# A change to a kernel

A Trainium2 kernel in Tile for eight cores. Each change is traced through the code before it is run; then its result is given, and at the end why.

## The inputs

From the reference program:

~~~python
D_MODEL = 1024
BATCH = 1
SEQ = 512
DEPTH = 2
N_A_LAYERS = DEPTH // 2
N_B_LAYERS = DEPTH - N_A_LAYERS
D_FF = 256 * ((8 * D_MODEL // 3 + 255) // 256)
CONV_WIDTH = 3
HEAD_DIM = 64
N_HEADS = D_MODEL // (2 * HEAD_DIM)
Q_BLOCK = 128
EPS = 1e-6
LAMBDA_STD = 0.1
kernel_name = "yoco_shortconv_diffattn_macaron"
_drawn_inputs = setup_float32
def setup_float32(seed: int = 0) -> dict:
    key = jax.random.key(0)
    ks = jax.random.split(key, 20)
    f32 = jnp.float32
    nrm = lambda k, shape, fan_in: jax.random.normal(k, shape, f32) * (fan_in ** -0.5)
    return {
        "x": jax.random.normal(ks[0], (BATCH, SEQ, D_MODEL), f32),
        "g_norm": 1.0 + 0.02 * jax.random.normal(ks[1], (DEPTH, 6, D_MODEL), f32),
        "w_ffn_gate": nrm(ks[2], (DEPTH, 2, D_MODEL, D_FF), D_MODEL),
        "w_ffn_up": nrm(ks[3], (DEPTH, 2, D_MODEL, D_FF), D_MODEL),
        "w_ffn_down": nrm(ks[4], (DEPTH, 2, D_FF, D_MODEL), D_FF),
        "w_conv_in": nrm(ks[5], (N_A_LAYERS, D_MODEL, 3 * D_MODEL), D_MODEL),
        "w_conv": nrm(ks[6], (N_A_LAYERS, CONV_WIDTH, D_MODEL), CONV_WIDTH),
        "w_conv_out": nrm(ks[7], (N_A_LAYERS, D_MODEL, D_MODEL), D_MODEL),
        "g_kv": 1.0 + 0.02 * jax.random.normal(ks[8], (D_MODEL,), f32),
        "w_kv": nrm(ks[9], (D_MODEL, 2 * D_MODEL), D_MODEL),
        "w_q": nrm(ks[10], (N_B_LAYERS, D_MODEL, D_MODEL), D_MODEL),
        "lambda_q1": LAMBDA_STD * jax.random.normal(ks[11], (N_B_LAYERS, HEAD_DIM), f32),
        "lambda_k1": LAMBDA_STD * jax.random.normal(ks[12], (N_B_LAYERS, HEAD_DIM), f32),
        "lambda_q2": LAMBDA_STD * jax.random.normal(ks[13], (N_B_LAYERS, HEAD_DIM), f32),
        "lambda_k2": LAMBDA_STD * jax.random.normal(ks[14], (N_B_LAYERS, HEAD_DIM), f32),
        "g_subln": 1.0 + 0.02 * jax.random.normal(ks[15], (N_B_LAYERS, 2 * HEAD_DIM), f32),
        "w_o": nrm(ks[16], (N_B_LAYERS, D_MODEL, D_MODEL), D_MODEL),
    }
def setup_float32(seed=0):
    import zlib
    import numpy as np
    out = dict(_drawn_inputs(seed))
    spreads = {}
    factors = {'g_kv': 3.571, 'lambda_k2': 2.741, 'g_subln': 5.225}
    for name, (base, spread) in spreads.items():
        noise = np.random.default_rng([zlib.crc32(name.encode()), seed]).standard_normal(out[name].shape)
        drawn = base * np.exp(spread * noise) if base else spread * noise
        out[name] = __import__('jax').numpy.asarray(drawn.astype(out[name].dtype))
    for name, factor in factors.items():
        out[name] = (out[name] * factor).astype(out[name].dtype)
    return out
def setup_inputs():
    return {k: jnp.asarray(v).astype(jnp.bfloat16) for k, v in setup_float32(0).items()}
~~~

## The kernel

This version passes the check below. Parts that the changes do not touch are left out, as marked.

~~~python
import math
import concourse.bass as bass
from concourse import masks, mybir
BF = mybir.dt.bfloat16
F32 = mybir.dt.float32
ACT = mybir.ActivationFunctionType
ALU = mybir.AluOpType
AX = mybir.AxisListType
NCORES = 8
S = 512
D = 1024
KB = D // 128
FFC = 352
FFP = 384
NCH = 4
CT = S // NCH
OT = CT // NCORES
EPS = 1e-6
LAMBDA_INIT = 0.8 - 0.6 * math.exp(-0.3 * 1)
NEG = -1e30
CORES = ("core_a", "core_b", "hbm")
def input_shard_spec():
    return {
        "w_ffn_gate": (None, None, None, CORES),
        "w_ffn_up": (None, None, None, CORES),
        "w_ffn_down": (None, None, CORES, None),
        "w_conv_out": (None, CORES, None),
        "w_q": (None, None, CORES),
        "w_o": (None, CORES, None),
        "w_conv": (None, None, CORES),
    }
AFTER = {"PE": 0.20, "DVE": 0.14, "ACT": 0.15, "POOL": 0.15, "SP": 0.0, "DMA": 0.4}
class Slot:
    def __init__(self, tag, make):
        self.tag, self.make, self.tile, self.users = tag, make, None, 0
    def __getitem__(self, key):
        return self.tile[key]
class Op:
    __slots__ = ("eng", "dur", "fn", "deps", "prio", "seq", "takes", "uses", "start", "end", "lag", "earliest", "sem")
class Plan:
    def __init__(self, capacity):
        self.ops, self.capacity = [], capacity
        self.writer, self.readers = {}, {}
    def op(self, eng, dur, fn, reads=(), writes=(), prio=0.0, after=(), lag=0.0):
        o = Op()
        o.eng, o.dur, o.fn, o.prio, o.seq = eng, dur, fn, prio, len(self.ops)
        o.lag, o.start, o.end, o.earliest = lag, None, None, 0.0
        deps = {id(d): d for d in after}
        o.takes, o.uses = [], []
        for v in (*reads, *writes):
            if isinstance(v, Slot) and v not in o.uses:
                o.uses.append(v)
                if not v.users:
                    o.takes.append(v)
                v.users += 1
        for v in reads:
            if v in self.writer:
                deps[id(self.writer[v])] = self.writer[v]
            self.readers.setdefault(v, []).append(o)
        for v in writes:
            if v in self.writer and self.writer[v] is not o:
                deps[id(self.writer[v])] = self.writer[v]
            for r in self.readers.pop(v, ()):
                if r is not o:
                    deps[id(r)] = r
            self.writer[v] = o
        o.deps = list(deps.values())
        self.ops.append(o)
        return o
    def schedule(self):
# ... lines 71 to 74 left out
        for o in self.ops:
            waits[o] = len(o.deps)
            for d in o.deps:
                users.setdefault(d, []).append(o)
# ... lines 79 to 83 left out
        while remaining:
            progress = False
            for eng, todo in cand.items():
# ... lines 87 to 117 left out
                for u in users.get(o, ()):
                    waits[u] -= 1
                    if not waits[u]:
                        t = u.earliest
                        for d in u.deps:
# ... lines 123 to 129 left out
            times += [t for todo in cand.values() for t, _ in todo if t > now + 1e-9]
            if not times:
                print([(o.seq,o.eng,o.prio,[v.tag for v in o.uses],[d.seq for d in o.deps if d.end is None]) for o in self.ops if o.end is None][:12])
                print(free, [(e, [(o.prio, [v.tag for v in o.takes]) for _, o in t]) for e, t in cand.items()])
            assert times, "the plan cannot run"
            now = min(times)
# ... lines 136 to 138 left out
        self.makespan = max(clock.values())
        return order
def kernel(tc, ins, outs):
    nc = tc.nc
    out = outs[0]
    groups = [list(range(NCORES))]
    x_in = ins["x"][0]
    CAP = {"gu": 4, "dn": 3, "st": 1, "part": 3, "hid": 3, "sg": 2, "gs": 2, "f": 3, "sq": 3, "r": 4, "h": 4,
           "hk": 3, "cs": 2, "z": 2, "bz": 2, "p": 2, "a": 2, "aT": 2, "sm": 4, "osq": 2, "ors": 2, "on": 2, "vT": 2,
           "junk": 2, "xn": 2, "ft": 2}
    plan = Plan(CAP)
    with (
        tc.sbuf_pool(name="const", bufs=1) as cp,
        tc.sbuf_pool(name="work", bufs=1) as wp,
        tc.psum_pool(name="ps", bufs=1) as pp,
    ):
        pid = nc.sync.partition_id()
        def slot(tag, shape, dt, name):
            pool = pp if tag in ("gu", "dn", "st") else wp
            return Slot(tag, lambda: pool.tile(shape, dt, name=name, tag=tag, bufs=CAP[tag]))
        def const(shape, dt, name):
            return cp.tile(shape, dt, name=name)
        def pe(n, cols=128):
            return n * max(cols / 1.95, 25.0) / 1000
        def act(n, sbuf=False, ptr=False):
            return ((n + (112 if sbuf else 61)) / 1.2 + (95 if ptr else 0)) / 1000
        def dve(n):
            return (n + 66) / 0.96 / 1000
        def pool_tt(n):
            return 0.18 + n * 1.8 / 1000
        nc.scalar.preload_act_table_set("natural_log_exp_and_others")
        epst = const([128, 1], F32, "epst")
        nc.vector.memset(epst[:], EPS)
        tiny = const([128, 1], F32, "tiny")
        nc.vector.memset(tiny[:], 2.0 ** -64)
        nl64 = const([128, 1], F32, "nl64")
        nc.vector.memset(nl64[:], -64.0 * math.log(2.0))
        ones_d = const([128, 128], BF, "ones_d")
        nc.vector.memset(ones_d[:], 1.0 / D)
        ones_v = const([128, 128], BF, "ones_v")
        nc.vector.memset(ones_v[:], 1.0 / 128)
        prow = const([128, 128], BF, "prow")
        nc.vector.memset(prow[:], 0.0)
        cu = const([128, 2 + S], F32, "cu")
        nc.vector.memset(cu[:, 0:2], 0.0)
        qp = [const([128, 2, CT], BF, f"qp{c}") for c in range(NCH)]
        for c in range(NCH):
            nc.vector.memset(qp[c][:], 0.0)
        wg, wu, wd = [], [], []
        for f in range(4):
            wg.append(const([128, KB, FFP], BF, f"wg{f}"))
            wu.append(const([128, KB, FFP], BF, f"wu{f}"))
            wd.append(const([128, 3, D], BF, f"wd{f}"))
        xt = [const([128, D], BF, f"xt{c}") for c in range(NCH)]
        xown = const([NCH * OT, D], BF, "xown")
        lam_in = const([128, 4, 64], BF, "lam_in")
        wci = const([128, KB, 3, 128], BF, "wci")
        wco = const([128, D], BF, "wco")
        wkv = const([128, KB, 2, 128], BF, "wkv")
        wq = const([128, KB, 128], BF, "wq")
        wo = const([128, D], BF, "wo")
        gcol = const([128, 128], F32, "gcol")
        lprod = const([128, 2, 64], F32, "lprod")
        lsum = const([128, 2], F32, "lsum")
        lexp = const([128, 2], F32, "lexp")
        nlam = const([128, 1], F32, "nlam")
        rs_buf = [[const([128, NCORES, KB * OT], BF, f"rs{p}_{c}") for c in range(NCH)] for p in range(2)]
        ag_buf = [[const([128, NCORES, KB * OT], BF, f"ag{p}_{c}") for c in range(NCH)] for p in range(2)]
        kv_buf = [const([128, NCORES, KB * OT], BF, f"kv_{c}") for c in range(NCH)]
        h0 = [const([128, KB, CT], BF, f"h0_{c}") for c in range(NCH)]
        xres = [const([128, KB, OT], F32, f"xres{c}") for c in range(NCH)]
        kT = const([128, S], BF, "kT")
        vv = const([128, NCH, 128], BF, "vv")
        ident = const([128, 128], BF, "ident")
        cmask = const([128, 128], BF, "cmask")
        masks.make_identity(nc, ident[:])
        nc.gpsimd.dma_start(out=prow[0:96, :], in_=ins["g_norm"].rearrange("l i (b f) -> (l i b) f", f=128))
        nc.gpsimd.dma_start(out=prow[96:104, :], in_=ins["g_kv"].rearrange("(b f) -> b f", f=128))
        nc.gpsimd.dma_start(out=prow[104:107, :], in_=ins["w_conv"][0])
        nc.gpsimd.dma_start(out=prow[107:108, :], in_=ins["g_subln"][:, :])
        masks.make_causal_mask(nc, cmask[:], mask_val=NEG)
        for f in range(4):
            nc.gpsimd.memset(wg[f][:, :, FFC:FFP], 0.0)
            nc.gpsimd.memset(wu[f][:, :, FFC:FFP], 0.0)
            nc.gpsimd.memset(wd[f][96:128, 2, :], 0.0)
        recent = []
        def load(key, us, dst, src, inflight):
            box = {}
            def issue():
                d = nc.sync.dma_start(out=dst, in_=src)
                box["ins"] = d.ins
                if len(recent) >= inflight and inflight:
                    tc.add_manual_dep(d.ins, recent[-inflight].name,
                                      mybir.DependencyInfo(mybir.DependencyClass.Sync, mybir.DependencyReason.DATA),
                                      reason="pace the weight loads")
                recent.append(d.ins)
            after = []
            if inflight and len(loads) >= inflight:
                after = [loads[-inflight]]
            o = plan.op("SP", 0.4, issue, after=after)
            d = plan.op("DMA", us, None, reads=(), writes=(key,), after=(o,), lag=0.9)
            d_start_lag[id(o)] = 0.65
            o.lag = 0.65
            loads.append(d)
        loads, d_start_lag = [], {}
        def load_gu(f, inflight):
            l, i = divmod(f, 2)
            for k in range(0, KB, 4):
                for w, src in ((wg, "w_ffn_gate"), (wu, "w_ffn_up")):
                    load(("w", src, f, k), 1.09, w[f][:, k:k + 4, 0:FFC],
                         ins[src][l, i, k * 128:(k + 4) * 128, :].rearrange("(k p) f -> p k f", p=128), inflight)
        def load_d(f, inflight):
            l, i = divmod(f, 2)
            load(("wd", f, 0), 1.59, wd[f][:, 0:2, :],
                 ins["w_ffn_down"][l, i, 0:256, :].rearrange("(k p) d -> p k d", p=128), inflight)
            load(("wd", f, 2), 0.6, wd[f][0:96, 2, :], ins["w_ffn_down"][l, i, 256:352, :], inflight)
        load(("xt", 0), 0.76, xt[0][:], x_in[0:CT, :], 0)
        load_gu(0, 0)
        for c in range(1, NCH):
            load(("xt", c), 0.76, xt[c][:], x_in[c * CT:(c + 1) * CT, :], 0)
        load_d(0, 0)
        for c in range(NCH):
            load(("xown", c), 0.1, xown[c * OT:(c + 1) * OT, :], x_in[bass.ds(pid * OT + c * CT, OT), :], 0)
        for j in (1, 2, 0):
            load(("wci", j), 1.46, wci[:, :, j, :],
                 ins["w_conv_in"][0].rearrange("(k p) n -> p k n", p=128)[:, :, bass.ds(pid * 128 + j * D, 128)], 3)
        load(("wco",), 0.76, wco[:], ins["w_conv_out"][0], 3)
        load_gu(1, 3)
        load_d(1, 3)
        load_gu(2, 3)
        load_d(2, 3)
        for j in range(2):
            load(("wkv", j), 1.46, wkv[:, :, j, :],
                 ins["w_kv"].rearrange("(k p) n -> p k n", p=128)[:, :, bass.ds(pid * 128 + j * D, 128)], 3)
        load(("wq",), 1.46, wq[:], ins["w_q"][0].rearrange("(k p) n -> p k n", p=128), 3)
        load(("wo",), 0.76, wo[:], ins["w_o"][0], 3)
        for j, n in enumerate(("lambda_q1", "lambda_k1", "lambda_q2", "lambda_k2")):
            load(("lam", j), 0.1, lam_in[:, j, :], ins[n][0].partition_broadcast(128), 3)
        load_gu(3, 3)
        load_d(3, 3)
        gps = slot("gu", [128, 128], BF, "gps")
        plan.op("PE", 0.1, lambda: nc.tensor.transpose(gps[:], prow[:], ident[:]), writes=(gps,)).earliest = 3.5
        def gcols():
            nc.vector.tensor_copy(gcol[:], gps[:])
            for i in (1, 5, 7, 11):
                nc.vector.tensor_scalar(out=gcol[:, i * 8:i * 8 + 8], in0=gcol[:, i * 8:i * 8 + 8],
                                        scalar1=0.5, scalar2=None, op0=ALU.mult)
            nc.vector.tensor_scalar(out=gcol[:, 107:108], in0=gcol[:, 107:108],
                                    scalar1=1.0 - LAMBDA_INIT, scalar2=None, op0=ALU.mult)
        plan.op("DVE", 0.9, gcols, reads=(gps,), writes=("gcol",))
        def gain(idx, n=OT):
            return gcol[:, idx * 8:idx * 8 + 8].unsqueeze(2).to_broadcast([128, KB, n])
        def emit_lambda(prio):
            lv = lam_in[:].rearrange("p (a b) f -> p a b f", a=2)
            def first():
                nc.vector.tensor_tensor(out=lprod[:], in0=lv[:, :, 0, :], in1=lv[:, :, 1, :], op=ALU.mult)
                nc.vector.tensor_reduce(out=lsum[:], in_=lprod[:], axis=AX.X, op=ALU.add)
            def last():
                nc.vector.tensor_tensor(out=nlam[:], in0=lexp[:, 1:2], in1=lexp[:, 0:1], op=ALU.subtract)
                nc.vector.tensor_scalar(out=nlam[:], in0=nlam[:], scalar1=-LAMBDA_INIT, scalar2=None, op0=ALU.add)
            plan.op("DVE", 0.5, first, reads=[("lam", j) for j in range(4)], writes=("lsum",), prio=prio)
            plan.op("ACT", 0.1, lambda: nc.scalar.activation(out=lexp[:], in_=lsum[:], func=ACT.Exp),
                    reads=("lsum",), writes=("lexp",), prio=prio)
            plan.op("DVE", 0.3, last, reads=("lexp",), writes=("nlam",), prio=prio)
# ... lines 303 to 305 left out
        with tc.collective(replica_groups=groups, shared_outs=shared, sems=n_sems) as cc:
            sem_iter = iter(cc.sems)
            def send(reads, key, dst, src, prio, **pattern):
                def issue():
                    sem = next(sem_iter)
                    inc = cc.remote_dma_broadcast_einops(dst, src(), remote_sem=sem, **pattern)
                    cc.wait_inc(sem, inc, acquire=[dst])
                o = plan.op("POOL", 0.08, issue, reads=reads, prio=prio, lag=0.2)
                plan.op("DMA", 0.73, None, reads=reads, writes=(key,), after=(o,), prio=prio)
            def prep(c, prio):
                junk = slot("junk", [128, D], BF, "junk")
                ss = slot("r", [128, OT], F32, "ss")
                xn = slot("xn", [128, D], BF, "xn")
                ps = slot("gu", [128, KB, CT], BF, "xtp")
                plan.op("ACT", 1.05, lambda: nc.scalar.activation(out=junk[:], in_=xt[c][:], func=ACT.Square,
                                                                  accum_out=ss[:, 0:1]),
                        reads=(("xt", c),), writes=(junk, ss), prio=prio)
                plan.op("ACT", 0.1, lambda: nc.scalar.activation(out=ss[:, 1:2], in_=ss[:, 0:1], func=ACT.Ln,
                                                                 scale=1.0 / D, bias=epst[:]), writes=(ss,), prio=prio)
                plan.op("ACT", 0.1, lambda: nc.scalar.activation(out=ss[:, 2:3], in_=ss[:, 1:2], func=ACT.Exp, scale=-0.5),
                        writes=(ss,), prio=prio)
                plan.op("DVE", 0.34, lambda: nc.vector.tensor_scalar(out=xn[:], in0=xt[c][:], scalar1=ss[:, 2:3],
                                                                     scalar2=None, op0=ALU.mult),
                        reads=(("xt", c), ss), writes=(xn,), prio=prio)
                def tr():
                    for k in range(KB):
                        nc.tensor.transpose(ps[:, k, :], xn[:, k * 128:(k + 1) * 128], ident[:])
                plan.op("PE", pe(8) * 1.5, tr, reads=(xn,), writes=(ps,), prio=prio)
                plan.op("DVE", dve(1024), lambda: nc.vector.tensor_tensor(out=h0[c][:], in0=ps[:], in1=gain(0, CT),
                                                                          op=ALU.mult),
                        reads=(ps, "gcol"), writes=(("ag", 0, c),), prio=prio)
            def prep_own(prio):
                ps = slot("gu", [128, KB, NCH * OT], BF, "xop")
                def tr():
                    for k in range(KB):
                        nc.tensor.transpose(ps[:, k, :], xown[:, k * 128:(k + 1) * 128], ident[:NCH * OT, :NCH * OT])
                plan.op("PE", pe(8, 64), tr, reads=[("xown", c) for c in range(NCH)], writes=(ps,), prio=prio)
                for c in range(NCH):
                    plan.op("DVE", dve(128), lambda c=c: nc.vector.tensor_copy(xres[c][:], ps[:, :, c * OT:(c + 1) * OT]),
                            reads=(ps,), writes=(("x", c),), prio=prio)
            def rhs_of(s, c, k):
                if s == 0:
                    return h0[c][:, k, :]
                return ag_buf[(s - 1) % 2][c][:, :, k * OT:(k + 1) * OT]
            def new_dn():
                return [slot("dn", [128, 4, CT], F32, f"dn{i}") for i in range(2)]
            def send_partial(s, c, dn, prio):
                part = slot("part", [128, NCORES, KB, OT], BF, "part")
                def evac(i):
                    pv = part[:].rearrange("p s m t -> p m s t")[:, 4 * i:4 * i + 4]
                    nc.scalar.copy(out=pv, in_=dn[i][:].rearrange("p m (s t) -> p m s t", s=NCORES))
                for i in range(2):
                    plan.op("ACT", act(512), lambda i=i: evac(i), reads=(dn[i],), writes=((part, i), part) if not i else ((part, i),),
                            prio=prio)
                send([(part, 0), (part, 1), part], ("rs", s, c), rs_buf[s % 2][c][:],
                     lambda: part[:].rearrange("p s m t -> p s (m t)"), prio, rearrange="R p S f -> S p R f")
            def out_proj(dn, i, w, rhs, nb):
                for m in range(4 * i, 4 * i + 4):
                    for b in range(nb):
                        nc.tensor.matmul(dn[i][:, m % 4, :], lhsT=w(b, m), rhs=rhs(b), start=b == 0, stop=b == nb - 1)
            def ffn(s, c, f, prio):
                hid = slot("hid", [128, 3, CT], BF, "hid")
                gate = slot("gu", [128, 3, CT], F32, "gate")
                up = slot("gu", [128, 3, CT], F32, "up")
                sg = slot("sg", [128, 3, CT], F32, "sg")
                gs = slot("gs", [128, 3, CT], F32, "gs")
                def mm(dst, w, b, ks):
                    for k in ks:
                        nc.tensor.matmul(dst[:, b, :], lhsT=w[:, k, b * 128:(b + 1) * 128], rhs=rhs_of(s, c, k),
                                         start=k == 0, stop=k == KB - 1)
                for dst, w, src in ((gate, wg[f], "w_ffn_gate"), (up, wu[f], "w_ffn_up")):
                    for b in range(3):
                        plan.op("PE", pe(8), lambda dst=dst, w=w, b=b: mm(dst, w, b, range(KB)),
                                reads=(("ag", s, c), ("w", src, f, 0), ("w", src, f, 4)),
                                writes=(dst, up), prio=prio)
                plan.op("ACT", act(384), lambda: nc.scalar.activation(out=sg[:], in_=gate[:], func=ACT.Exp, scale=-1.0),
                        reads=(gate,), writes=(sg,), prio=prio)
                plan.op("ACT", act(384, True, True), lambda: nc.scalar.activation(
                    out=sg[:], in_=sg[:], func=ACT.Ln, scale=2.0 ** -64, bias=tiny[:]), writes=(sg,), prio=prio)
                plan.op("ACT", act(384, True, True), lambda: nc.scalar.activation(
                    out=sg[:], in_=sg[:], func=ACT.Exp, scale=-1.0, bias=nl64[:]), writes=(sg,), prio=prio)
                plan.op("DVE", dve(384), lambda: nc.vector.tensor_tensor(out=gs[:], in0=gate[:], in1=sg[:], op=ALU.mult),
                        reads=(gate, sg), writes=(gs,), prio=prio)
                plan.op("DVE", dve(384), lambda: nc.vector.tensor_tensor(out=hid[:], in0=up[:], in1=gs[:], op=ALU.mult),
                        reads=(up, gs), writes=(hid,), prio=prio)
                dn = new_dn()
                for i in range(2):
                    plan.op("PE", pe(12), lambda i=i: out_proj(dn, i, lambda b, m: wd[f][:, b, m * 128:(m + 1) * 128],
                                                               lambda b: hid[:, b, :], 3),
                            reads=(hid, ("wd", f, 0), ("wd", f, 2)), writes=(dn[i],) if i else (dn[0], dn[1]), prio=prio)
                send_partial(s, c, dn, prio)
            def conv(s, c, prio):
# ... lines 398 to 401 left out
                bz = slot("bz", [128, CT], BF, "bz")
                def mm(dst, j):
                    for k in range(KB):
                        nc.tensor.matmul(dst(), lhsT=wci[:, k, j, :], rhs=rhs_of(s, c, k), start=k == 0, stop=k == KB - 1)
# ... lines 406 to 409 left out
                plan.op("DVE", dve(128), lambda: nc.vector.tensor_tensor(out=cu[:, 2 + o:2 + o + CT], in0=up[:], in1=cs[:],
                                                                         op=ALU.mult),
                        reads=(up, cs), writes=(("cu", c),), prio=prio)
                def tap(i):
                    src = cu[:, o + i:o + i + CT]
                    w = gcol[:, 104 + i:105 + i]
                    if i == 0:
                        nc.vector.tensor_scalar(out=z[:], in0=src, scalar1=w, scalar2=None, op0=ALU.mult)
                    else:
                        nc.vector.scalar_tensor_tensor(out=z[:], in0=src, scalar=w, in1=z[:], op0=ALU.mult, op1=ALU.add)
# ... lines 420 to 422 left out
                plan.op("DVE", dve(128), lambda: nc.vector.tensor_tensor(out=bz[:], in0=bc[:, 0, :], in1=z[:], op=ALU.mult),
                        reads=(bc, (bc, 0), z), writes=(bz,), prio=prio)
# ... lines 425 to 430 left out
            def kv(c, prio):
                ps = slot("gu", [128, 2, CT], F32, "kvp")
                vps = slot("gu", [128, CT], BF, "vps")
                vT = slot("vT", [128, CT], BF, "vT")
                def mm(j):
                    for k in range(KB):
                        nc.tensor.matmul(ps[:, j, :], lhsT=wkv[:, k, j, :], rhs=kv_buf[c][:, :, k * OT:(k + 1) * OT],
                                         start=k == 0, stop=k == KB - 1)
                plan.op("PE", pe(8), lambda: mm(1), reads=(("kvx", c), ("wkv", 1)), writes=(ps, vps), prio=prio)
                plan.op("PE", pe(8), lambda: mm(0), reads=(("kvx", c), ("wkv", 0)), writes=((ps, 0), ps), prio=prio)
                plan.op("DVE", dve(128), lambda: nc.vector.tensor_copy(vT[:], ps[:, 1, :]), reads=(ps,), writes=(vT,), prio=prio)
                plan.op("ACT", act(128), lambda: nc.scalar.copy(out=kT[:, c * CT:(c + 1) * CT], in_=ps[:, 0, :]),
                        reads=(ps, (ps, 0)), writes=(("k", c),), prio=prio)
                plan.op("PE", pe(1), lambda: nc.tensor.transpose(vps[:], vT[:], ident[:]), reads=(vT,), writes=(vps,), prio=prio)
                plan.op("DVE", dve(128), lambda: nc.vector.tensor_copy(vv[:, c, :], vps[:]), reads=(vps,), writes=(("v", c),),
                        prio=prio)
            def attn(s, c, prio):
                nk = (c + 1) * CT
                qps = slot("gu", [128, CT], F32, "qps")
                def mmq():
                    for k in range(KB):
                        nc.tensor.matmul(qps[:], lhsT=wq[:, k, :], rhs=rhs_of(s, c, k), start=k == 0, stop=k == KB - 1)
# ... lines 453 to 455 left out
                plan.op("DVE", dve(128), lambda: nc.vector.tensor_copy(qp[c][64:128, 1, :], qps[64:128, :]),
                        reads=(qps,), writes=(("q1", c),), prio=prio)
# ... lines 458 to 461 left out
                def scores(j):
                    if c:
                        nc.tensor.matmul(sc[j][:, 0:c * CT], lhsT=qp[c][:, j, :], rhs=kT[:, 0:c * CT], start=True, stop=True)
                    nc.tensor.matmul(sc[j][:, c * CT:nk], lhsT=qp[c][:, j, :], rhs=kT[:, c * CT:nk], start=True, stop=False)
                    nc.tensor.matmul(sc[j][:, c * CT:nk], lhsT=ident[:], rhs=cmask[:], start=False, stop=True)
# ... lines 467 to 470 left out
                    plan.op("DVE", dve(nk), lambda j=j: nc.vector.tensor_reduce(out=mx[:, j:j + 1], in_=sc[j][:, 0:nk],
                                                                                axis=AX.X, op=ALU.max),
                            reads=(sc[j],), writes=((mx, j), mx), prio=prio)
                    plan.op("DVE", dve(2), lambda j=j: nc.vector.tensor_scalar(
                        out=mx[:, 2 + j:3 + j], in0=mx[:, j:j + 1], scalar1=-0.125, scalar2=None, op0=ALU.mult),
                        reads=((mx, j),), writes=((mx, 2 + j), mx), prio=prio)
# ... lines 477 to 480 left out
                def norm():
                    nc.vector.reciprocal(mx[:, 6:8], mx[:, 4:6])
                    nc.vector.tensor_tensor(out=mx[:, 7:8], in0=mx[:, 7:8], in1=nlam[:], op=ALU.mult)
                plan.op("DVE", 0.3, norm, reads=("nlam", (mx, 4), (mx, 5)), writes=((mx, 6), mx), prio=prio)
                plan.op("DVE", (nk / 4 + 120) / 960, lambda: nc.vector.tensor_scalar(
                    out=p[:, 0, 0:nk], in0=p[:, 0, 0:nk], scalar1=mx[:, 6:7], scalar2=None, op0=ALU.mult),
                    reads=((mx, 6), mx), writes=((p, 0), p), prio=prio)
                plan.op("DVE", dve(nk) + 0.06, lambda: nc.vector.scalar_tensor_tensor(
                    out=a[:, 0:nk], in0=p[:, 1, 0:nk], scalar=mx[:, 7:8], in1=p[:, 0, 0:nk], op0=ALU.mult, op1=ALU.add),
                    reads=((mx, 6), mx, (p, 0), (p, 1), p), writes=(a,), prio=prio)
                aps = slot("gu", [128, NCH, CT], BF, "aps")
                ops = slot("gu", [128, CT], F32, "ops")
                aT = slot("aT", [128, NCH, CT], BF, "aT")
                def tr():
                    for kb in range(c + 1):
                        nc.tensor.transpose(aps[:, kb, :], a[:, kb * CT:(kb + 1) * CT], ident[:])
# ... lines 497 to 499 left out
                def av():
                    for kb in range(c + 1):
                        nc.tensor.matmul(ops[:], lhsT=vv[:, kb, :], rhs=aT[:, kb, :], start=kb == 0, stop=kb == c)
# ... lines 503 to 507 left out
                plan.op("ACT", act(128), lambda: nc.scalar.activation(out=osq[:], in_=ops[:], func=ACT.Square),
                        reads=(ops,), writes=(osq,), prio=prio)
                plan.op("PE", pe(1), lambda: nc.tensor.matmul(oms[:], lhsT=ones_v[:], rhs=osq[:], start=True, stop=True),
                        reads=(osq,), writes=(oms,), prio=prio)
                plan.op("ACT", act(128, False, True), lambda: nc.scalar.activation(out=ors[:], in_=oms[:], func=ACT.Ln,
                                                                                   bias=epst[:]),
                        reads=(oms,), writes=(ors,), prio=prio)
                plan.op("ACT", act(128, True), lambda: nc.scalar.activation(out=ors[:], in_=ors[:], func=ACT.Exp, scale=-0.5),
                        writes=(ors,), prio=prio)
                plan.op("DVE", dve(128) + 0.06, lambda: nc.vector.scalar_tensor_tensor(
                    out=on[:], in0=ops[:], scalar=gcol[:, 107:108], in1=ors[:], op0=ALU.mult, op1=ALU.mult),
                    reads=(ops, ors), writes=(on,), prio=prio)
                dn = new_dn()
                for i in range(2):
                    plan.op("PE", pe(4), lambda i=i: out_proj(dn, i, lambda b, m: wo[:, m * 128:(m + 1) * 128],
                                                              lambda b: on[:], 1),
                            reads=(on, ("wo",)), writes=(dn[i],) if i else (dn[0], dn[1]), prio=prio)
                send_partial(s, c, dn, prio)
            def stat(src, dep, prio):
                sq = slot("sq", [128, KB, OT], BF, "sq")
                ps = slot("st", [128, OT], F32, "stp")
                r = slot("r", [128, OT], F32, "r")
                plan.op("ACT", act(128, True), lambda: nc.scalar.activation(out=sq[:], in_=src()[:], func=ACT.Square),
                        reads=(dep,), writes=(sq,), prio=prio)
                def mm():
                    for k in range(KB):
                        nc.tensor.matmul(ps[:], lhsT=ones_d[:], rhs=sq[:, k, :], start=k == 0, stop=k == KB - 1)
                plan.op("PE", pe(8, 16), mm, reads=(sq,), writes=(ps,), prio=prio)
                plan.op("ACT", act(16, False, True), lambda: nc.scalar.activation(out=r[:], in_=ps[:], func=ACT.Ln, bias=epst[:]),
                        reads=(ps,), writes=(r,), prio=prio)
                plan.op("ACT", act(16, True), lambda: nc.scalar.activation(out=r[:], in_=r[:], func=ACT.Exp, scale=-0.5),
                        writes=(r,), prio=prio)
                return r
            def over_blocks(r):
                return r[:].unsqueeze(1).to_broadcast([128, KB, OT])
            POST = {0: 1, 1: 3, 2: 5, 3: 7, 4: 9, 5: 11}
            NEXT = {0: 2, 1: 4, 2: 6, 3: 8, 4: 10}
            def post(s, c, prio):
                rbuf = rs_buf[s % 2][c]
                f = slot("f", [128, KB, OT], F32, "f")
                fg = slot("f", [128, KB, OT], F32, "fg")
                plan.op("DVE", dve(1024), lambda: nc.vector.tensor_reduce(
                    out=f[:].rearrange("p m t -> p (m t)"), in_=rbuf[:].rearrange("p r f -> p f r"), axis=AX.X, op=ALU.add),
                    reads=(("rs", s, c),), writes=(f, fg), prio=prio)
                plan.op("POOL", pool_tt(128), lambda: nc.gpsimd.tensor_tensor(out=fg[:], in0=f[:], in1=gain(POST[s]), op=ALU.mult),
                        reads=(f, "gcol"), writes=(fg,), prio=prio)
                rf = stat(lambda: f, f, prio)
                plan.op("DVE", dve(128), lambda: nc.vector.tensor_tensor(out=fg[:], in0=fg[:], in1=over_blocks(rf), op=ALU.mult),
                        reads=(rf,), writes=(fg,), prio=prio)
                if s == 5:
# ... lines 558 to 560 left out
                    plan.op("DVE", dve(128), lambda: nc.vector.tensor_tensor(out=xb[:], in0=xres[c][:], in1=fg[:], op=ALU.add),
                            reads=(fg, ("x", c)), writes=(xb,), prio=prio)
                    def tr():
                        for k in range(KB):
                            nc.tensor.transpose(ps[:, k, :], xb[:, k, :], ident[:])
                    plan.op("PE", pe(8), tr, reads=(xb,), writes=(ps,), prio=prio)
                    plan.op("DVE", dve(1024), lambda: nc.vector.tensor_copy(ft[:], ps[:].rearrange("t k p -> t (k p)")),
                            reads=(ps,), writes=(ft,), prio=prio)
# ... lines 569 to 572 left out
                plan.op("DVE", dve(128), lambda: nc.vector.tensor_tensor(out=xres[c][:], in0=xres[c][:], in1=fg[:], op=ALU.add),
                        reads=(fg,), writes=(("x", c),), prio=prio)
# ... lines 575 to 580 left out
                plan.op("DVE", dve(128), lambda: nc.vector.tensor_tensor(out=h[:], in0=xg[:], in1=over_blocks(rx), op=ALU.mult),
                        reads=(xg, rx), writes=(h,), prio=prio)
# ... lines 583 to 600 left out
            for s in range(6):
                for c in range(NCH):
                    n = float(NCH * s + c)
                    if s == 1:
                        conv(s, c, n)
                    elif s == 4:
                        if c == 0:
                            emit_lambda(n)
                        attn(s, c, n)
                    else:
                        ffn(s, c, {0: 0, 2: 1, 3: 2, 5: 3}[s], n)
                    post(s, c, n)
            order = plan.schedule()
            print("plan makespan", plan.makespan)
            with tc.manual_schedule():
                for o in order:
                    for v in o.takes:
                        v.tile = v.make()
                    if o.fn is not None:
                        o.fn()
~~~

## The check

Each version is built for the chip and then run in the instruction-level simulator with its race detector on. The run must end, and the outputs must be finite and agree with the reference within bounds. A version can fail by a data race, a semaphore race, a deadlock, NaN or inf, wrong values, a read of memory that it has not written, or a refusal by the build. The simulator fills memory that was never written with NaN and refuses most reads of bytes that still belong to an earlier tile. Tile gives a tile its slot at its first write; tiles of one tag take their slots in the order in which the code first writes them, while other ready work may be reordered; a deadlock over slots is found when the kernel is built.

## Change 1, to the kernel above

~~~diff
--- before.py
+++ after.py
@@ -36,7 +36,7 @@
     def __getitem__(self, key):
         return self.tile[key]
 class Op:
-    __slots__ = ("eng", "dur", "fn", "deps", "prio", "seq", "takes", "uses", "start", "end", "lag", "earliest", "sem")
+    __slots__ = ("eng", "dur", "fn", "deps", "prio", "seq", "takes", "uses", "start", "end", "lag", "earliest", "ret")
 class Plan:
     def __init__(self, capacity):
         self.ops, self.capacity = [], capacity
@@ -44,7 +44,7 @@
     def op(self, eng, dur, fn, reads=(), writes=(), prio=0.0, after=(), lag=0.0):
         o = Op()
         o.eng, o.dur, o.fn, o.prio, o.seq = eng, dur, fn, prio, len(self.ops)
-        o.lag, o.start, o.end, o.earliest = lag, None, None, 0.0
+        o.lag, o.start, o.end, o.earliest, o.ret = lag, None, None, 0.0, None
         deps = {id(d): d for d in after}
         o.takes, o.uses = [], []
         for v in (*reads, *writes):
@@ -143,7 +143,7 @@
     out = outs[0]
     groups = [list(range(NCORES))]
     x_in = ins["x"][0]
-    CAP = {"gu": 4, "dn": 3, "st": 1, "part": 3, "hid": 3, "sg": 2, "gs": 2, "f": 3, "sq": 3, "r": 4, "h": 4,
+    CAP = {"gu": 4, "dn": 3, "st": 1, "part": 3, "hid": 3, "sg": 2, "gs": 2, "f": 3, "sq": 3, "sr": 3, "r": 4, "h": 4,
            "hk": 3, "cs": 2, "z": 2, "bz": 2, "p": 2, "a": 2, "aT": 2, "sm": 4, "osq": 2, "ors": 2, "on": 2, "vT": 2,
            "junk": 2, "xn": 2, "ft": 2}
     plan = Plan(CAP)
@@ -166,7 +166,6 @@
             return (n + 66) / 0.96 / 1000
         def pool_tt(n):
             return 0.18 + n * 1.8 / 1000
-        nc.scalar.preload_act_table_set("natural_log_exp_and_others")
         epst = const([128, 1], F32, "epst")
         nc.vector.memset(epst[:], EPS)
         tiny = const([128, 1], F32, "tiny")
@@ -178,7 +177,9 @@
         ones_v = const([128, 128], BF, "ones_v")
         nc.vector.memset(ones_v[:], 1.0 / 128)
         prow = const([128, 128], BF, "prow")
-        nc.vector.memset(prow[:], 0.0)
+        nc.vector.memset(prow[96:128, :], 0.0)
+        nc.scalar.dma_start(out=prow[0:96, :], in_=ins["g_norm"].rearrange("l i (b f) -> (l i b) f", f=128))
+        nc.scalar.preload_act_table_set("natural_log_exp_and_others")
         cu = const([128, 2 + S], F32, "cu")
         nc.vector.memset(cu[:, 0:2], 0.0)
         qp = [const([128, 2, CT], BF, f"qp{c}") for c in range(NCH)]
@@ -212,72 +213,76 @@
         ident = const([128, 128], BF, "ident")
         cmask = const([128, 128], BF, "cmask")
         masks.make_identity(nc, ident[:])
-        nc.gpsimd.dma_start(out=prow[0:96, :], in_=ins["g_norm"].rearrange("l i (b f) -> (l i b) f", f=128))
-        nc.gpsimd.dma_start(out=prow[96:104, :], in_=ins["g_kv"].rearrange("(b f) -> b f", f=128))
-        nc.gpsimd.dma_start(out=prow[104:107, :], in_=ins["w_conv"][0])
-        nc.gpsimd.dma_start(out=prow[107:108, :], in_=ins["g_subln"][:, :])
+        nc.scalar.dma_start(out=prow[96:104, :], in_=ins["g_kv"].rearrange("(b f) -> b f", f=128))
+        nc.scalar.dma_start(out=prow[104:107, :], in_=ins["w_conv"][0])
+        nc.scalar.dma_start(out=prow[107:108, :], in_=ins["g_subln"][:, :])
         masks.make_causal_mask(nc, cmask[:], mask_val=NEG)
         for f in range(4):
             nc.gpsimd.memset(wg[f][:, :, FFC:FFP], 0.0)
             nc.gpsimd.memset(wu[f][:, :, FFC:FFP], 0.0)
             nc.gpsimd.memset(wd[f][96:128, 2, :], 0.0)
-        recent = []
-        def load(key, us, dst, src, inflight):
-            box = {}
+        def load(key, us, dst, src, gate=None):
             def issue():
                 d = nc.sync.dma_start(out=dst, in_=src)
-                box["ins"] = d.ins
-                if len(recent) >= inflight and inflight:
-                    tc.add_manual_dep(d.ins, recent[-inflight].name,
+                if gate is not None:
+                    tc.add_manual_dep(d.ins, gate.ret.ins.name,
                                       mybir.DependencyInfo(mybir.DependencyClass.Sync, mybir.DependencyReason.DATA),
                                       reason="pace the weight loads")
-                recent.append(d.ins)
-            after = []
-            if inflight and len(loads) >= inflight:
-                after = [loads[-inflight]]
-            o = plan.op("SP", 0.4, issue, after=after)
-            d = plan.op("DMA", us, None, reads=(), writes=(key,), after=(o,), lag=0.9)
-            d_start_lag[id(o)] = 0.65
-            o.lag = 0.65
-            loads.append(d)
-        loads, d_start_lag = [], {}
-        def load_gu(f, inflight):
+            o = plan.op("SP", 0.4, issue, after=(gate,) if gate else (), lag=0.65)
+            plan.op("DMA", us, None, writes=(key,), after=(o,), lag=0.9)
+        def load_gu(f, k, which, gate=None):
             l, i = divmod(f, 2)
-            for k in range(0, KB, 4):
-                for w, src in ((wg, "w_ffn_gate"), (wu, "w_ffn_up")):
-                    load(("w", src, f, k), 1.09, w[f][:, k:k + 4, 0:FFC],
-                         ins[src][l, i, k * 128:(k + 4) * 128, :].rearrange("(k p) f -> p k f", p=128), inflight)
-        def load_d(f, inflight):
+            w, src = ((wg, "w_ffn_gate"), (wu, "w_ffn_up"))[which]
+            load(("w", src, f, k), 1.09, w[f][:, k:k + 4, 0:FFC],
+                 ins[src][l, i, k * 128:(k + 4) * 128, :].rearrange("(k p) f -> p k f", p=128), gate)
+        def load_d(f, j, gate=None):
             l, i = divmod(f, 2)
-            load(("wd", f, 0), 1.59, wd[f][:, 0:2, :],
-                 ins["w_ffn_down"][l, i, 0:256, :].rearrange("(k p) d -> p k d", p=128), inflight)
-            load(("wd", f, 2), 0.6, wd[f][0:96, 2, :], ins["w_ffn_down"][l, i, 256:352, :], inflight)
-        load(("xt", 0), 0.76, xt[0][:], x_in[0:CT, :], 0)
-        load_gu(0, 0)
-        for c in range(1, NCH):
-            load(("xt", c), 0.76, xt[c][:], x_in[c * CT:(c + 1) * CT, :], 0)
+            if not j:
+                load(("wd", f, 0), 1.59, wd[f][:, 0:2, :],
+                     ins["w_ffn_down"][l, i, 0:256, :].rearrange("(k p) d -> p k d", p=128), gate)
+            else:
+                load(("wd", f, 2), 0.6, wd[f][0:96, 2, :], ins["w_ffn_down"][l, i, 256:352, :], gate)
+        def load_x(c):
+            load(("xt", c), 0.76, xt[c][:], x_in[c * CT:(c + 1) * CT, :])
+        def load_cols(key, dst, name, j, gate):
+            w = ins[name][0] if len(ins[name].shape) == 3 else ins[name]
+            load(key, 1.46, dst, w.rearrange("(k p) n -> p k n", p=128)[:, :, bass.ds(pid * 128 + j * D, 128)], gate)
+        load_x(0)
+        for k in (0, 4):
+            for which in range(2):
+                load_gu(0, k, which)
+        load_x(1)
         load_d(0, 0)
-        for c in range(NCH):
-            load(("xown", c), 0.1, xown[c * OT:(c + 1) * OT, :], x_in[bass.ds(pid * OT + c * CT, OT), :], 0)
-        for j in (1, 2, 0):
-            load(("wci", j), 1.46, wci[:, :, j, :],
-                 ins["w_conv_in"][0].rearrange("(k p) n -> p k n", p=128)[:, :, bass.ds(pid * 128 + j * D, 128)], 3)
-        load(("wco",), 0.76, wco[:], ins["w_conv_out"][0], 3)
-        load_gu(1, 3)
-        load_d(1, 3)
-        load_gu(2, 3)
-        load_d(2, 3)
-        for j in range(2):
-            load(("wkv", j), 1.46, wkv[:, :, j, :],
-                 ins["w_kv"].rearrange("(k p) n -> p k n", p=128)[:, :, bass.ds(pid * 128 + j * D, 128)], 3)
-        load(("wq",), 1.46, wq[:], ins["w_q"][0].rearrange("(k p) n -> p k n", p=128), 3)
-        load(("wo",), 0.76, wo[:], ins["w_o"][0], 3)
-        for j, n in enumerate(("lambda_q1", "lambda_k1", "lambda_q2", "lambda_k2")):
-            load(("lam", j), 0.1, lam_in[:, j, :], ins[n][0].partition_broadcast(128), 3)
-        load_gu(3, 3)
-        load_d(3, 3)
+        load_d(0, 1)
+        load_x(2)
+        load(("xown",), 0.2, xown[:].rearrange("(c t) d -> c t d", c=NCH),
+             x_in.rearrange("(c q) d -> c q d", c=NCH)[:, bass.ds(pid * OT, OT), :])
+        load_x(3)
+        LATER = {
+            0: [lambda g: load_cols(("wci", 1), wci[:, :, 1, :], "w_conv_in", 1, g),
+                lambda g: load_cols(("wci", 2), wci[:, :, 2, :], "w_conv_in", 2, g)],
+            1: [lambda g: load_cols(("wci", 0), wci[:, :, 0, :], "w_conv_in", 0, g),
+                lambda g: load(("wco",), 0.76, wco[:], ins["w_conv_out"][0], g)],
+            2: [lambda g: load_gu(1, 0, 0, g), lambda g: load_gu(1, 4, 0, g)],
+            3: [lambda g: load_gu(1, 0, 1, g), lambda g: load_gu(1, 4, 1, g)],
+            4: [lambda g: load_d(1, 0, g)],
+            5: [lambda g: load_d(1, 1, g)],
+            6: [lambda g: load_gu(2, 0, 0, g)],
+            7: [lambda g: load_gu(2, 4, 0, g)],
+            8: [lambda g: load_gu(2, 0, 1, g), lambda g: load_gu(2, 4, 1, g)],
+            9: [lambda g: load_d(2, 0, g), lambda g: load_d(2, 1, g)],
+            10: [lambda g: load_cols(("wkv", 1), wkv[:, :, 1, :], "w_kv", 1, g),
+                 lambda g: load_cols(("wkv", 0), wkv[:, :, 0, :], "w_kv", 0, g)],
+            11: [lambda g: load(("wq",), 1.46, wq[:], ins["w_q"][0].rearrange("(k p) n -> p k n", p=128), g)],
+            12: [lambda g: load(("wo",), 0.76, wo[:], ins["w_o"][0], g)] + [
+                lambda g, j=j, n=n: load(("lam", j), 0.1, lam_in[:, j, :], ins[n][0].partition_broadcast(128), g)
+                for j, n in enumerate(("lambda_q1", "lambda_k1", "lambda_q2", "lambda_k2"))],
+            13: [lambda g: load_gu(3, 0, 0, g), lambda g: load_gu(3, 4, 0, g)],
+            14: [lambda g: load_gu(3, 0, 1, g), lambda g: load_gu(3, 4, 1, g)],
+            15: [lambda g: load_d(3, 0, g), lambda g: load_d(3, 1, g)],
+        }
         gps = slot("gu", [128, 128], BF, "gps")
-        plan.op("PE", 0.1, lambda: nc.tensor.transpose(gps[:], prow[:], ident[:]), writes=(gps,)).earliest = 3.5
+        plan.op("PE", 0.1, lambda: nc.tensor.transpose(gps[:], prow[:], ident[:]), writes=(gps,)).earliest = 2.5
         def gcols():
             nc.vector.tensor_copy(gcol[:], gps[:])
             for i in (1, 5, 7, 11):
@@ -331,15 +336,17 @@
                     for k in range(KB):
                         nc.tensor.transpose(ps[:, k, :], xn[:, k * 128:(k + 1) * 128], ident[:])
                 plan.op("PE", pe(8) * 1.5, tr, reads=(xn,), writes=(ps,), prio=prio)
-                plan.op("DVE", dve(1024), lambda: nc.vector.tensor_tensor(out=h0[c][:], in0=ps[:], in1=gain(0, CT),
-                                                                          op=ALU.mult),
-                        reads=(ps, "gcol"), writes=(("ag", 0, c),), prio=prio)
+                for k in (0, 4):
+                    plan.op("DVE", dve(512), lambda k=k: nc.vector.tensor_tensor(
+                        out=h0[c][:, k:k + 4, :], in0=ps[:, k:k + 4, :],
+                        in1=gcol[:, k:k + 4].unsqueeze(2).to_broadcast([128, 4, CT]), op=ALU.mult),
+                        reads=(ps, "gcol"), writes=(("ag", 0, c, k),), prio=prio)
             def prep_own(prio):
                 ps = slot("gu", [128, KB, NCH * OT], BF, "xop")
                 def tr():
                     for k in range(KB):
                         nc.tensor.transpose(ps[:, k, :], xown[:, k * 128:(k + 1) * 128], ident[:NCH * OT, :NCH * OT])
-                plan.op("PE", pe(8, 64), tr, reads=[("xown", c) for c in range(NCH)], writes=(ps,), prio=prio)
+                plan.op("PE", pe(8, 64), tr, reads=(("xown",),), writes=(ps,), prio=prio)
                 for c in range(NCH):
                     plan.op("DVE", dve(128), lambda c=c: nc.vector.tensor_copy(xres[c][:], ps[:, :, c * OT:(c + 1) * OT]),
                             reads=(ps,), writes=(("x", c),), prio=prio)
@@ -353,12 +360,14 @@
                 part = slot("part", [128, NCORES, KB, OT], BF, "part")
                 def evac(i):
                     pv = part[:].rearrange("p s m t -> p m s t")[:, 4 * i:4 * i + 4]
-                    nc.scalar.copy(out=pv, in_=dn[i][:].rearrange("p m (s t) -> p m s t", s=NCORES))
+                    return nc.scalar.copy(out=pv, in_=dn[i][:].rearrange("p m (s t) -> p m s t", s=NCORES))
                 for i in range(2):
-                    plan.op("ACT", act(512), lambda i=i: evac(i), reads=(dn[i],), writes=((part, i), part) if not i else ((part, i),),
+                    last = plan.op("ACT", act(512), lambda i=i: evac(i), reads=(dn[i],), writes=((part, i), part) if not i else ((part, i),),
                             prio=prio)
                 send([(part, 0), (part, 1), part], ("rs", s, c), rs_buf[s % 2][c][:],
                      lambda: part[:].rearrange("p s m t -> p s (m t)"), prio, rearrange="R p S f -> S p R f")
+                for ld in LATER.get(NCH * s + c, ()):
+                    ld(last)
             def out_proj(dn, i, w, rhs, nb):
                 for m in range(4 * i, 4 * i + 4):
                     for b in range(nb):
@@ -372,8 +381,12 @@
                 def mm(dst, w, b, ks):
                     for k in ks:
                         nc.tensor.matmul(dst[:, b, :], lhsT=w[:, k, b * 128:(b + 1) * 128], rhs=rhs_of(s, c, k),
-                                         start=k == 0, stop=k == KB - 1)
-                for dst, w, src in ((gate, wg[f], "w_ffn_gate"), (up, wu[f], "w_ffn_up")):
+                                         start=k == 0 and (s > 0 or b == 0), stop=k == KB - 1 and (s > 0 or b == 2))
+                for k in (0, 4) if not s else ():
+                    for dst, w, src in ((gate, wg[f], "w_ffn_gate"), (up, wu[f], "w_ffn_up")):
+                        plan.op("PE", pe(12), lambda dst=dst, w=w, k=k: [mm(dst, w, b, range(k, k + 4)) for b in range(3)],
+                                reads=(("ag", s, c, k), ("w", src, f, k)), writes=(dst, up), prio=prio)
+                for dst, w, src in ((gate, wg[f], "w_ffn_gate"), (up, wu[f], "w_ffn_up")) if s else ():
                     for b in range(3):
                         plan.op("PE", pe(8), lambda dst=dst, w=w, b=b: mm(dst, w, b, range(KB)),
                                 reads=(("ag", s, c), ("w", src, f, 0), ("w", src, f, 4)),
@@ -524,15 +537,19 @@
                             reads=(on, ("wo",)), writes=(dn[i],) if i else (dn[0], dn[1]), prio=prio)
                 send_partial(s, c, dn, prio)
             def stat(src, dep, prio):
-                sq = slot("sq", [128, KB, OT], BF, "sq")
+                sq = slot("sq", [128, OT, KB], F32, "sq")
+                sr = slot("sr", [128, OT], BF, "sr")
                 ps = slot("st", [128, OT], F32, "stp")
                 r = slot("r", [128, OT], F32, "r")
-                plan.op("ACT", act(128, True), lambda: nc.scalar.activation(out=sq[:], in_=src()[:], func=ACT.Square),
-                        reads=(dep,), writes=(sq,), prio=prio)
-                def mm():
-                    for k in range(KB):
-                        nc.tensor.matmul(ps[:], lhsT=ones_d[:], rhs=sq[:, k, :], start=k == 0, stop=k == KB - 1)
-                plan.op("PE", pe(8, 16), mm, reads=(sq,), writes=(ps,), prio=prio)
+                plan.op("ACT", act(128, True), lambda: nc.scalar.activation(
+                    out=sq[:].rearrange("p t m -> p m t"), in_=src()[:], func=ACT.Square),
+                    reads=(dep,), writes=(sq,), prio=prio)
+                def fold():
+                    with nc.allow_low_precision("rounded once per partition, averaged over 128"):
+                        nc.vector.tensor_reduce(out=sr[:], in_=sq[:], axis=AX.X, op=ALU.add)
+                plan.op("DVE", dve(128), fold, reads=(sq,), writes=(sr,), prio=prio)
+                plan.op("PE", 0.03, lambda: nc.tensor.matmul(ps[:], lhsT=ones_d[:], rhs=sr[:], start=True, stop=True),
+                        reads=(sr,), writes=(ps,), prio=prio)
                 plan.op("ACT", act(16, False, True), lambda: nc.scalar.activation(out=r[:], in_=ps[:], func=ACT.Ln, bias=epst[:]),
                         reads=(ps,), writes=(r,), prio=prio)
                 plan.op("ACT", act(16, True), lambda: nc.scalar.activation(out=r[:], in_=r[:], func=ACT.Exp, scale=-0.5),
@@ -617,4 +634,4 @@
                     for v in o.takes:
                         v.tile = v.make()
                     if o.fn is not None:
-                        o.fn()
+                        o.ret = o.fn()
~~~

### Trace

1. Hunks in order.
 - `Op.__slots__`: `sem` becomes `ret`, set to None and later to `o.fn()`.
 - CAP gains `"sr": 3`.
 - `preload_act_table_set` moves behind a scalar-queue DMA.
 - `prow`: the memset shrinks to rows 96:128, and its four DMAs move from gpsimd to scalar.
 - `load`: pacing by earlier loads becomes pacing by a `gate` op. The loads after f=0 move into `LATER`, registered in `send_partial`.
 - `xown`: four DMAs and keys become one DMA and the key `("xown",)`.
 - `gps`: earliest 2.5.
 - `prep`: two half multiplies, keys `("ag", 0, c, k)`.
 - `evac` returns its copy.
 - `ffn` at s=0: k is split in halves, with new start/stop flags.
 - `stat`: squares go to F32 [128,16,8], are folded on VectorE to BF [128,16], then one matmul follows.

2. `prow`: does every row have a writer before the transpose? `g_norm` has 2*6*8 = 96 rows (0:96). The memset covers 96:128, then 8 rows of `g_kv`, 3 of `w_conv` and 1 of `g_subln` reach row 108, so 108:128 stay zero. The memset starts at partition 96 with 32 rows. The DMAs are BF to BF with no cast, so the scalar queue is legal. The three small DMAs follow the memset in code, and Tile orders overlapping writes and the later transpose. Closed.

3. `ret`: is it set before `gate.ret.ins.name` is read? The SP op has `after=(gate,)`, so it is emitted after the gate op, and the last loop line stores `o.ret = o.fn()`. The gate is `last`, the i=1 copy, whose `evac` now returns the instruction. Closed. The removed `recent` waits only paced loads; each weight tile is written once into its own bytes, so no WAR wait went with them.

4. PSUM flags at s=0. `gate` is [128,3,128] F32 = 1536 B, one bank. First op, k=0..3: b=0,k=0 has start and clears the bank's bits over all four quadrants; b=0,k=1 adds. b=1,k=0 has no start, finds clear bits at columns 128:256 and overwrites; k=1 adds. b=2 does likewise. Second op, k=4..7: all bits are set and every matmul adds; b=2,k=7 carries stop. The Trainium skill's PSUM page allows this idiom, with `first_mm` only on the first matmul in the bank and disjoint columns. `up` has its own bank. Both ops write `(dst, up)`, so plan order keeps the halves in sequence. Closed.

5. h0 halves: k=0 writes blocks 0:4 with gain columns 0:4; k=4 writes 4:8 with 4:8, as `gain(0)` did. `ffn` reads `("ag", 0, c, k)` and `("w", src, 0, k)`, both written under those names. The printed readers of `("ag", s, c)` run with s>0. Closed.

6. `stat`: the output view `p t m -> p m t` matches the source's [128,8,16], and the fold over m gives [128,16]. `ones_d` is 1/1024, so 128 partitions of 8-block sums give the mean. The BF rounding is once per partition, under `allow_low_precision`. `sr` is read by the matmul after the fold under the slot key. `sq` doubles to 512 B, three slots: small growth. Closed.

7. Registration order of `LATER`: a plan read registered before its writer gets no edge. At n=0 and 1, `wci` and `wco`; conv reads at n=4. At n=2..5, f=1; read from n=8. At 6..9, f=2; read from 12. At 11 and 12, `wq`, `wo` and `lam`; read from 16. At 13..15, f=3; read from 20. These hold.

8. `wkv` is registered at n=10, inside `ffn(2,2)`. Is any `kv(c)` registered earlier? `kv` reads `("wkv", 1)` and `("wkv", 0)`; formerly the writers stood first, before any compute op. The printed main loop does not call `kv`; its caller lies in left-out lines. A call from `post(2,0)` at n=8 would have no edge, a call from n=11 on would. This stays open and does not decide.

9. `xown`, the new DMA. Destination: `xown[:].rearrange("(c t) d -> c t d", c=NCH)`, a 64-partition tile of 1024 BF, so dims are c: step 16 rows, count 4; t: step 1 row, count 16; d: 1024. Source: `x_in` as (4,128,1024) sliced at pid*16; the last core takes 112:128, in bounds, and row (c,t) is the intended token. Is the destination legal? The non-leading dim t steps whole partitions. The Trainium skill's DMA page warns that an SBUF-side pattern whose non-leading dim steps partitions builds and runs but mis-addresses, since the partition comes from dim 0 only and later steps run inside that partition's row.

10. Following that: c=0 names partition 0, c=1 16, c=2 32, c=3 48. Trip t=0 lands at bytes 0:2048 of those rows; t=1 at 2048:4096, beyond the tile's 2 KiB row; t=15 ends at 32 KiB, inside whatever is allocated after. Partitions 1..15, 17..31, 33..47 and 49..63 of `xown` get nothing. The old code sent four DMAs, each with 16 partitions in dim 0.

11. Reader: `nc.tensor.transpose(ps[:, k, :], xown[:, ...])` takes all 64 partitions, for k = 0..7. Under step 10, 60 of them were never written. The dims c and t are flatly contiguous (16 rows by 16), so a builder that merges them into 64 partitions would reach the intended bytes. No printed line does that merge, and the source's 128-row c step cannot merge.

12. SP order: could gated loads deadlock? Each is emitted after its gate, in one topological order, and gates depend only on earlier stages' weights. Closed. `gps` at 2.5 moves only the plan time; Tile orders the read of `prow`.

13. Weighing: the flags, folds, `prow` and pacing close on their lines. The riskiest access is the `xown` destination, whose partition-stepping inner dim would leave rows unwritten before the transpose reads them, on every schedule. The `wkv` order is a second, open place with the same kind of symptom. The forecast is a read of never-written bytes, held with moderate confidence because a merged pattern would be harmless.

Verdict before the run: it reads memory that it has not written, or goes out of bounds (chance of passing: 45 in 100).

### Result

The version read memory that it had not written, or went out of bounds.

~~~text
concourse.bass_interp.WorkerFailure: Worker process crashed during simulation: 1 (exit code 1), 2 (exit code 1), 3 (exit code 1), 4 (exit code 1), 5 (exit code 1), 6 (exit code 1), 7 (exit code 1), 8 (exit code 1)
Worker 1 raised ValueError: xown_145: access pattern [[16384, 4], [1, 16384]] at element offset 0, with 2-byte elements, spans bytes [0, 32768) of each partition, counted from the tensor's first byte there, but the tensor's bytes there are [0, 2048). On trn2 a run past the end does not wrap into the next partition: it lands on whatever is allocated after the tensor in the same one. Keep the access inside the tensor, or allocate one tensor that covers the whole range
(The other workers' errors are in this exception's `raised`, and on stderr.)
~~~

## Trying a fix

Steps 9 and 10 found it: `[[16384, 4], [1, 16384]]` is c stepping 16 rows, then t and d merged to 16384 elements, 32768 bytes against the row's 2048. The partitions must come from dim 0; to go back to the row slices of the version before the change, four 16-row DMAs, each with its own key, are needed.

~~~diff
--- before.py
+++ after.py
@@ -256,6 +256,6 @@
         load_d(0, 1)
         load_x(2)
-        load(("xown",), 0.2, xown[:].rearrange("(c t) d -> c t d", c=NCH),
-             x_in.rearrange("(c q) d -> c q d", c=NCH)[:, bass.ds(pid * OT, OT), :])
+        for c in range(NCH):
+            load(("xown", c), 0.1, xown[c * OT:(c + 1) * OT, :], x_in[bass.ds(pid * OT + c * CT, OT), :])
         load_x(3)
         LATER = {
@@ -347,5 +347,5 @@
                     for k in range(KB):
                         nc.tensor.transpose(ps[:, k, :], xown[:, k * 128:(k + 1) * 128], ident[:NCH * OT, :NCH * OT])
-                plan.op("PE", pe(8, 64), tr, reads=(("xown",),), writes=(ps,), prio=prio)
+                plan.op("PE", pe(8, 64), tr, reads=[("xown", c) for c in range(NCH)], writes=(ps,), prio=prio)
                 for c in range(NCH):
                     plan.op("DVE", dve(128), lambda c=c: nc.vector.tensor_copy(xres[c][:], ps[:, :, c * OT:(c + 1) * OT]),
~~~

Each DMA now takes its 16 partitions from dim 0 and stays within 2048 bytes of a row, so all 64 rows exist before the transpose, which waits for four keys. No space is added. The remaining risk is the one of step 8: if a left-out line calls `kv` before n=10, its read of `wkv` has no writer yet and the plan sets the load behind it. That, and the new `stat` path, keep the chance moderate. Chance of passing: 68 in 100.

The patched version passed the check.

The run confirms the four row-slice loads; the patched version was not run on a chip. This cures the fault and gives up only the merged `xown` DMA and its key. "each with its own key, are needed" is too strong: with one shared key, `self.writer` would chain the loads and the reader would wait for the last. The try's "the plan sets the load behind it" is also not exact: `load` names the key only on its DMA op, whose `fn` is None, so an earlier-registered `kv` would hold back that modelled transfer but not the SP op that issues the load. The `wkv` risk rests on left-out lines; at key 10 it passed. No printed load repeats the slip.

## Why change 1 failed

The Trainium skill's SBUF and DMA pages give the rule: an SBUF operand's partition comes from dim 0 alone, and every later dim runs on inside that partition. Before the change each load named `xown[c * OT:(c + 1) * OT, :]`, with its partitions in dim 0. The fault is real on a chip: the DMA page says that such a pattern builds, runs and puts data in unrelated SBUF bytes, and rows such as 1 to 15 of `xown` would stay unloaded.

The trace in hindsight. The forecast named the right class of failure. Steps 9 and 10 decided it and hold. Step 11's doubt, that a builder "merges them into 64 partitions", is settled: the message shows t and d merged inside the partition, with c left as dim 0. The run stopped at the DMA's own access, not at the transpose that step 11 followed, so step 13's "read of never-written bytes" is the wrong event: the message reports a destination past the tile's bytes. Step 8's open doubt on `wkv` rests on left-out lines; the patched version keeps that load at key 10 of `LATER` and passes the check.

To carry over. When several DMAs into row slices of an SBUF tile are merged through a rearrange that splits the partition axis, check that all partitions are still reached through dim 0, and compare the per-partition run in bytes with the tile's row.
